# A change to a kernel

A Trainium2 kernel in Tile for eight cores. Each change is traced through the code before it is run; then its result is given, and at the end why.

## The inputs

From the reference program:

~~~python
D_MODEL = 1024
BATCH = 1
SEQ = 1024
DEPTH = 1
POOL_WIDTH = 512
POOL_WINDOWS = (2, 4, 8, 16)
N_POOL_GROUPS = len(POOL_WINDOWS)
POOL_GROUP = POOL_WIDTH // N_POOL_GROUPS
N_Q_HEADS = 8
N_KV_HEADS = 2
HEAD_DIM = 64
Q_GROUP = N_Q_HEADS // N_KV_HEADS
Q_WIDTH = N_Q_HEADS * HEAD_DIM
KV_WIDTH = N_KV_HEADS * HEAD_DIM
WINDOW = 128
BLOCK = 128
N_BRANCHES = 2
IN_WIDTH = POOL_WIDTH + Q_WIDTH + 2 * KV_WIDTH + N_BRANCHES * D_MODEL
D_FF = ((8 * D_MODEL + 3 * 256 - 1) // (3 * 256)) * 256
EPS = 1e-6
kernel_name = "hybrid_pool_swa_gated_encoder"
_drawn_inputs = setup_float32
def setup_float32(seed: int = 0) -> dict:
    key = jax.random.key(0)
    ks = jax.random.split(key, 16)
    f32 = jnp.float32
    def dense(k, shape, fan_in):
        return jax.random.normal(k, shape, f32) * (fan_in ** -0.5)
    def gain(k, shape):
        return 1.0 + 0.05 * jax.random.normal(k, shape, f32)
    return {
        "x": jax.random.normal(ks[0], (BATCH, SEQ, D_MODEL), f32),
        "norm_mix": gain(ks[1], (DEPTH, D_MODEL)),
        "w_in": dense(ks[2], (DEPTH, D_MODEL, IN_WIDTH), D_MODEL),
        "w_pool_group": dense(ks[3], (DEPTH, N_POOL_GROUPS, POOL_GROUP, POOL_GROUP), POOL_GROUP),
        "pool_scale": gain(ks[4], (DEPTH, POOL_WIDTH)),
        "sink": 0.5 * jax.random.normal(ks[5], (DEPTH, N_Q_HEADS), f32),
        "w_pool_branch": dense(ks[6], (DEPTH, POOL_WIDTH, D_MODEL), POOL_WIDTH),
        "w_attn_branch": dense(ks[7], (DEPTH, Q_WIDTH, D_MODEL), Q_WIDTH),
        "w_out": dense(ks[8], (DEPTH, D_MODEL, D_MODEL), D_MODEL),
        "norm_ffn": gain(ks[9], (DEPTH, D_MODEL)),
        "w_ffn_gate": dense(ks[10], (DEPTH, D_MODEL, D_FF), D_MODEL),
        "w_ffn_up": dense(ks[11], (DEPTH, D_MODEL, D_FF), D_MODEL),
        "w_ffn_down": dense(ks[12], (DEPTH, D_FF, D_MODEL), D_FF),
        "norm_final": gain(ks[13], (D_MODEL,)),
    }
def setup_float32(seed=0):
    import zlib
    import numpy as np
    out = dict(_drawn_inputs(seed))
    spreads = {}
    factors = {'sink': 8.0}
    for name, (base, spread) in spreads.items():
        noise = np.random.default_rng([zlib.crc32(name.encode()), seed]).standard_normal(out[name].shape)
        drawn = base * np.exp(spread * noise) if base else spread * noise
        out[name] = __import__('jax').numpy.asarray(drawn.astype(out[name].dtype))
    for name, factor in factors.items():
        out[name] = (out[name] * factor).astype(out[name].dtype)
    return out
def setup_inputs():
    return {k: jnp.asarray(v).astype(jnp.bfloat16) for k, v in setup_float32(0).items()}
~~~

## The kernel

This version passes the check below.

~~~python
import numpy as np
import ml_dtypes
import concourse.bass as bass
import concourse.tile as tile
from concourse import mybir
from concourse.libnrt import (
    PhysicalAddress,
    get_dma_mask_from_physical,
    logical_to_physical_core_id,
)
from concourse.kernels.custom_comms.operand import DstId, remote_transfer
from concourse.masks import make_identity
BF = mybir.dt.bfloat16
F32 = mybir.dt.float32
ACT = mybir.ActivationFunctionType
ALU = mybir.AluOpType
NODE = 128
EPS = 1e-6
NEG = -1.0e30
def input_shard_spec():
    h = "hbm"
    return {
        "w_pool_group": (None, h, None, None),
        "pool_scale": (None, h),
        "sink": (None, h),
        "w_pool_branch": (None, None, h),
        "w_attn_branch": (None, None, h),
        "w_out": (None, h, None),
        "w_ffn_gate": (None, None, h),
        "w_ffn_up": (None, None, h),
        "w_ffn_down": (None, h, None),
    }
def dist_table():
    out = np.zeros((8, 128, 2, 384), np.float32)
    a = np.arange(128)[:, None]
    c = np.arange(384)[None, :]
    ad = np.abs(a - c + 128)
    for r in range(8):
        for i in range(2):
            kpos = (r // 2 * 2 + i - 1) * 128 + c
            ok = (ad <= 128) & (kpos >= 0) & (kpos < 1024)
            out[r, :, i, :] = np.where(ok, -ad * 2.0 ** (-4 * (r % 2)), NEG)
    return out.astype(ml_dtypes.bfloat16)
def pool_tables():
    win = (2, 4, 8, 16)
    main = np.zeros((8, 128, 2, 2, 256), np.float32)
    halo = np.zeros((8, 32, 2, 256), np.float32)
    for r in range(8):
        pair, par = r // 2, r % 2
        for g in range(2):
            w = win[2 * par + g]
            for tl in range(256):
                t = 256 * pair + tl
                lo, hi = max(t - w // 2, 0), min(t + w // 2, 1024)
                for s in range(lo, hi):
                    sl = s - 256 * pair
                    v = 1.0 / (hi - lo) - (1.0 if s == t else 0.0)
                    if 0 <= sl < 256:
                        main[r, sl % 128, sl // 128, g, tl] = v
                    elif sl < 0:
                        halo[r, sl + 16, g, tl] = v
                    else:
                        halo[r, sl - 256 + 16, g, tl] = v
    return main.astype(ml_dtypes.bfloat16), halo.astype(ml_dtypes.bfloat16)
def _phys(arm, rank):
    chip = arm.logical - arm.logical % 8
    return logical_to_physical_core_id(chip + rank, arm.node_id_4 & 1, trn_type="TRN2")
def kernel(tc, ins, outs):
    nc = tc.nc
    out = outs[0]
    x = ins["x"][0].rearrange("(b p) d -> b p d", p=128)
    w_in = ins["w_in"][0].rearrange("(ko p) n -> p ko n", p=128)
    from contextlib import ExitStack
    with ExitStack() as es:
        sb = es.enter_context(tc.sbuf_pool(name="sb", bufs=1))
        work = es.enter_context(tc.sbuf_pool(name="work", bufs=2))
        pp = es.enter_context(tc.tile_pool(name="pp", bufs=8, space=bass.MemoryType.PSUM))
        es.enter_context(tc.manual_schedule())
        mixes = ExitStack()
        scp = mixes.enter_context(tc.sbuf_pool(name="scp", bufs=4))
        mx = mixes.enter_context(tc.sbuf_pool(name="mx", bufs=1))
        def ps(shape, dt=F32):
            return pp.tile(shape, dt, tag="ps", name="ps")
        pool_r = sb.tile([128, 2, 256], BF, name="pool_r")
        attn_r = [sb.tile([128, 2, 128], BF, name=f"attn_r{i}") for i in range(2)]
        o_r = [sb.tile([128, 512], BF, name=f"o_r{i}") for i in range(4)]
        f_r = [sb.tile([128, 512], BF, name=f"f_r{i}") for i in range(4)]
        gat = [None] + [sb.tile([128, 1024], BF, name=f"gat{r}") for r in range(1, 8)]
        xs = [sb.tile([128, 1024], BF, name=f"xs{j}") for j in range(4)]
        for arm in tc.SwitchCoreId([mybir.EngineType.SP], n=NODE):
            b0 = arm.logical % 8 // 2 * 2
            for j in (1, 2, 0, 3):
                nc.sync.dma_start(xs[j][:], x[(b0 + j + 7) % 8])
        grow = sb.tile([18, 128], BF, name="grow")
        nc.sync.dma_start(grow[0:8, :], ins["norm_mix"][0].rearrange("(ko p) -> ko p", p=128))
        nc.sync.dma_start(grow[8:16, :], ins["norm_ffn"][0].rearrange("(ko p) -> ko p", p=128))
        nc.sync.dma_start(grow[16:18, :], ins["pool_scale"][0].rearrange("(g p) -> g p", p=128))
        pid = nc.sync.partition_id()
        par = pid % 2
        queue = []
        def load(dst, src, cap=4):
            d = nc.sync.dma_start(dst, src)
            if cap and len(queue) >= cap:
                tc.add_manual_dep(
                    d.ins,
                    queue[-cap],
                    mybir.DependencyInfo(mybir.DependencyClass.Sync, mybir.DependencyReason.DATA),
                    reason="short load queue",
                )
            queue.append(d.ins.name)
        def load_k(dst, src, n, step, cap=4):
            for k in range(0, n, step):
                e = min(n, k + step)
                load(dst[:, k:e, :], src[:, k:e, :], cap)
        wq = mx.tile([128, 8, 256], BF, name="wq")
        load_k(wq, w_in[:, :, bass.ds(par * 256 + 512, 256)], 8, 4, 0)
        ms = sb.tile([128, 4, 2], F32, name="ms")
        cols = sb.tile([128, 18], F32, name="cols")
        gain1, gain2, pscale = cols[:, 0:8], cols[:, 8:16], cols[:, 16:18]
        cc = es.enter_context(
            tc.collective(
                replica_groups=[list(range(8))],
                shared_outs=[t[:] for t in (pool_r, *attn_r, *o_r, *f_r, *gat[1:])],
                sems=11 + 7,
            )
        )
        def swap(slot, dst, src, expected=2500):
            sem = cc.sems[slot]
            for arm in tc.SwitchCoreId([mybir.EngineType.Pool], n=NODE):
                pa = PhysicalAddress.from_phys(arm.pa.phys ^ 1)
                cc.remote_dma_fused(
                    [
                        remote_transfer(
                            dst_ids=[DstId(rid=pa.rid, pnc=pa.pnc)],
                            dma_engine_mask=0xFFFF,
                            remote_sem=sem.sem,
                            src=src,
                            dst=dst,
                        )
                    ]
                )
            cc.wait_inc(sem, 16, acquire=[dst], expected_ns=expected)
        ident = sb.tile([128, 128], BF, name="ident")
        make_identity(nc, ident[:])
        neg_half = sb.tile([128, 1], F32, name="neg_half")
        nc.vector.memset(neg_half[:], -0.5)
        qsc = sb.tile([128, 2], F32, name="qsc")
        for a in range(2):
            for m in range(2):
                nc.vector.memset(qsc[a * 64 : a * 64 + 64, m : m + 1], 0.125 * 2.0 ** (2 * m + a + 1))
        nc.vector.memset(ms[:, 0, 0:1], EPS)
        nc.vector.memset(ms[:, 3, 0:1], EPS)
        warm = sb.tile([128, 512], BF, name="warm")
        nc.vector.memset(warm[:], 0.0)
        pw_ = ps([128, 512])
        for _ in range(10):
            nc.tensor.matmul(pw_[:], warm[:, 0:128], warm[:], start=True, stop=True)
        d_tab = nc.inline_tensor(dist_table(), name="d_tab")
        mm_np, mh_np = pool_tables()
        mm_tab = nc.inline_tensor(mm_np, name="mm_tab")
        mh_tab = nc.inline_tensor(mh_np, name="mh_tab")
        wkv = mx.tile([128, 8, 128], BF, name="wkv")
        load(wkv[:, :, 0:64], w_in[:, :, bass.ds(par * 64 + 1024, 64)], 0)
        load(wkv[:, :, 64:128], w_in[:, :, bass.ds(par * 64 + 1152, 64)], 0)
        d_sb = mx.tile([128, 2, 384], BF, name="d_sb")
        load(d_sb[:], d_tab[bass.ds(pid, 1)].rearrange("o p i k -> p (o i) k"), 0)
        sinkb = sb.tile([128, 4], BF, name="sinkb")
        load(sinkb[:], ins["sink"][0:1, :].to_broadcast([128, 4]), 0)
        wz = mx.tile([128, 8, 256], BF, name="wz")
        load_k(wz, w_in[:, :, bass.ds(par * 256, 256)], 8, 4, 0)
        mm_sb = mx.tile([128, 2, 2, 256], BF, name="mm_sb")
        load(mm_sb[:], mm_tab[bass.ds(pid, 1)].rearrange("o p s g t -> p (o s) g t"), 0)
        mh_sb = mx.tile([32, 2, 256], BF, name="mh_sb")
        load(mh_sb[:], mh_tab[bass.ds(pid, 1)].rearrange("o p g t -> p (o g) t"))
        wgrp = sb.tile([128, 2, 128], BF, name="wgrp")
        load(wgrp[:], ins["w_pool_group"][0].rearrange("g c d -> c g d"), 0)
        gfin = sb.tile([128, 1024], BF, name="gfin")
        wg = [mx.tile([128, 8, 512], BF, name=f"wg{b}") for b in range(2)]
        for b in range(2):
            load_k(wg[b], w_in[:, :, bass.ds(par * 512 + 1280 + 1024 * b, 512)], 8, 2, 0)
        wbr = [sb.tile([128, 4, 512], BF, name=f"wbr{b}") for b in range(2)]
        for b, n in enumerate(("w_pool_branch", "w_attn_branch")):
            src = ins[n][0].rearrange("(h ko p) n -> h p ko n", p=128, ko=2)
            load(wbr[b][:, 0:2, :], src[bass.ds(par, 1)].rearrange("o p k n -> p (o k) n"))
            load(wbr[b][:, 2:4, :], src[bass.ds(1 - par, 1)].rearrange("o p k n -> p (o k) n"))
        wo = sb.tile([128, 4, 1024], BF, name="wo")
        load_k(wo, ins["w_out"][0].rearrange("(ko p) n -> p ko n", p=128), 4, 1)
        wgate = sb.tile([128, 8, 1408], BF, name="wgate")
        wup = sb.tile([128, 8, 1408], BF, name="wup")
        sg = ins["w_ffn_gate"][0].rearrange("(ko p) n -> p ko n", p=128)
        su = ins["w_ffn_up"][0].rearrange("(ko p) n -> p ko n", p=128)
        fgrp = [(0, 4), (4, 8), (8, 11)]
        for f0, f1 in fgrp:
            s = slice(f0 * 128, f1 * 128)
            load_k(wgate[:, :, s], sg[:, :, s], 8, 2)
            load_k(wup[:, :, s], su[:, :, s], 8, 2)
        load(gfin[:], ins["norm_final"][:].unsqueeze(0).to_broadcast([128, 1024]))
        uT = [mx.tile([128, 8, 128], BF, name=f"uT{j}") for j in range(4)]
        rstd = sb.tile([128, 4], F32, name="rstd")
        H = (slice(0, 512), slice(512, 1024))
        def stat_dve(src, acc):
            sq = work.tile([128, 512], BF, tag="sq", name="sq")
            nc.vector.tensor_tensor_reduce(sq[:], src, src, 1.0 / 1024, EPS, ALU.mult, ALU.add, acc)
        def stat_act(src, acc):
            sq = work.tile([128, 512], BF, tag="sqa", name="sqa")
            nc.scalar.activation(sq[:], src, ACT.Square, scale=1.0 / 32, accum_out=acc)
        def rsq(dst, a, b):
            nc.gpsimd.tensor_tensor(a, a, b, ALU.add)
            nc.gpsimd.tensor_tensor(dst, a, neg_half[:, 0:1], ALU.pow)
        def xT(xn):
            pts = [ps([128, 4, 128], BF), ps([128, 4, 128], BF)]
            for k in range(8):
                nc.tensor.transpose(pts[k // 4][:, k % 4, :], xn[:, k * 128 : (k + 1) * 128], ident[:])
            return pts
        def evac_dve(dst, pts, gain, n=0):
            nc.vector.tensor_tensor(
                dst[:, 4 * n : 4 * n + 4, :],
                pts[n][:],
                gain[:, 4 * n : 4 * n + 4].unsqueeze(2).to_broadcast([128, 4, 128]),
                ALU.mult,
            )
        def evac_act(dst, pts, gain):
            for k in range(4):
                nc.scalar.activation(dst[:, 4 + k, :], pts[1][:, k, :], ACT.Copy, scale=gain[:, 4 + k : 5 + k])
        def stats1(j):
            stat_dve(xs[j][:, H[0]], ms[:, j, 0:1])
            stat_act(xs[j][:, H[1]], ms[:, j, 1:2])
            rsq(rstd[:, j : j + 1], ms[:, j, 0:1], ms[:, j, 1:2])
        qT = mx.tile([128, 2, 256], BF, name="qT")
        def q_mm(pq, i):
            for m in range(2):
                for k in range(8):
                    nc.tensor.matmul(
                        pq[:, m, :],
                        wq[:, k, m * 128 : (m + 1) * 128],
                        uT[i + 1][:, k, :],
                        start=k == 0,
                        stop=k == 7,
                    )
        def norm1_t(j):
            xn = work.tile([128, 1024], BF, tag="xn", name="xn")
            nc.vector.tensor_scalar(xn[:], xs[j][:], rstd[:, j : j + 1], None, ALU.mult)
            return xT(xn)
        def norm1_e(j, pt):
            evac_dve(uT[j], pt, gain1)
            evac_act(uT[j], pt, gain1)
        def stats1_act(j):
            sq = work.tile([128, 1024], BF, tag="sqf", name="sqf")
            nc.scalar.activation(sq[:], xs[j][:], ACT.Square, scale=1.0 / 32, accum_out=ms[:, j, 1:2])
            rsq(rstd[:, j : j + 1], ms[:, j, 0:1], ms[:, j, 1:2])
        pq = [ps([128, 2, 128]), ps([128, 2, 128])]
        stats1(1)
        stats1(2)
        stats1_act(0)
        stats1_act(3)
        pgr = ps([128, 18], BF)
        nc.tensor.transpose(pgr[:], grow[:], ident[0:18, 0:18])
        t1 = norm1_t(1)
        nc.vector.tensor_copy(cols[:], pgr[:])
        t2 = norm1_t(2)
        norm1_e(1, t1)
        norm1_e(2, t2)
        q_mm(pq[0], 0)
        t0 = norm1_t(0)
        evac_dve(uT[0], t0, gain1, 0)
        evac_dve(uT[0], t0, gain1, 1)
        t3 = norm1_t(3)
        norm1_e(3, t3)
        q_mm(pq[1], 1)
        for i in range(2):
            for m in range(2):
                nc.scalar.activation(
                    qT[:, m, i * 128 : (i + 1) * 128], pq[i][:, m, :], ACT.Copy, scale=qsc[:, m : m + 1]
                )
        sink = sb.tile([128, 4], F32, name="sink")
        nc.gpsimd.tensor_copy(sink[:], sinkb[:])
        uh = mx.tile([128, 8, 32], BF, name="uh")
        nc.gpsimd.tensor_copy(uh[:, :, 0:16], uT[0][:, :, 112:128])
        nc.gpsimd.tensor_copy(uh[:, :, 16:32], uT[3][:, :, 0:16])
        kT = mx.tile([128, 512], BF, name="kT")
        vT = mx.tile([128, 512], BF, name="vT")
        pkv = [ps([128, 2, 128]), ps([128, 2, 128])]
        for j in (1, 0, 2, 3):
            for k in range(8):
                nc.tensor.matmul(
                    pkv[j // 2][:, j % 2, :], wkv[:, k, :], uT[j][:, k, :], start=k == 0, stop=k == 7
                )
        for j in range(2):
            js = slice(j * 256, j * 256 + 256)
            pk = pkv[j][:].rearrange("p j t -> p (j t)")
            nc.scalar.copy(kT[0:64, js], pk[0:64, :])
            nc.vector.tensor_copy(kT[64:128, js], pk[0:64, :])
            nc.scalar.copy(vT[64:128, js], pk[64:128, :])
        scs = {}
        rmax = [sb.tile([128, 4], F32, name=f"rmax{i}") for i in range(2)]
        def scores(i):
            for h in range(4):
                a, hh = h % 2, h // 2
                pt = ps([128, 384])
                nc.tensor.matmul(
                    pt[:],
                    qT[a * 64 : a * 64 + 64, hh, i * 128 : (i + 1) * 128],
                    kT[a * 64 : a * 64 + 64, i * 128 : i * 128 + 384],
                    start=True,
                    stop=True,
                )
                sc = scp.tile([128, 384], F32, tag="sc", name="sc")
                scs[i, h] = sc
                nc.vector.tensor_tensor_reduce(
                    sc[:], pt[:], d_sb[:, i, :], 2.0 ** -(h + 1), -3.0e38, ALU.add, ALU.max, rmax[i][:, h : h + 1]
                )
        probs = [mx.tile([128, 4, 384], BF, name=f"p{i}") for i in range(2)]
        sums = [sb.tile([128, 4], F32, name=f"sums{i}") for i in range(2)]
        nm = [sb.tile([128, 4], F32, name=f"nm{i}") for i in range(2)]
        es_ = [sb.tile([128, 4], F32, name=f"es{i}") for i in range(2)]
        rden = [sb.tile([128, 4], F32, name=f"rden{i}") for i in range(2)]
        def soft_a(i):
            nc.vector.tensor_tensor(nm[i][:], rmax[i][:], sink[:], ALU.max)
            nc.vector.tensor_tensor(es_[i][:], sink[:], nm[i][:], ALU.subtract)
            nc.vector.tensor_scalar(nm[i][:], nm[i][:], -1.0, None, ALU.mult)
            nc.scalar.activation(es_[i][:], es_[i][:], ACT.Exp)
            for h in range(4):
                nc.scalar.activation(
                    probs[i][:, h, :], scs[i, h][:], ACT.Exp, bias=nm[i][:, h : h + 1], accum_out=sums[i][:, h : h + 1]
                )
        def soft_b(i):
            nc.vector.tensor_tensor(sums[i][:], sums[i][:], es_[i][:], ALU.add)
            nc.vector.reciprocal(rden[i][:], sums[i][:])
            for h in range(4):
                nc.vector.tensor_scalar(probs[i][:, h, :], probs[i][:, h, :], rden[i][:, h : h + 1], None, ALU.mult)
        z = mx.tile([128, 2, 256], BF, name="z")
        zh = mx.tile([32, 256], BF, name="zh")
        def z_mm(b):
            pz = ps([128, 256])
            for k in range(8):
                nc.tensor.matmul(pz[:], uT[b + 1][:, k, :], wz[:, k, :], start=k == 0, stop=k == 7)
            nc.scalar.copy(z[:, b, :], pz[:])
        z_mm(0)
        scores(0)
        v = mx.tile([128, 4, 64], BF, name="v")
        pv = ps([128, 4, 64], BF)
        for b in range(4):
            nc.tensor.transpose(pv[:, b, :], vT[64:128, b * 128 : (b + 1) * 128], ident[64:128, 64:128])
        z_mm(1)
        soft_a(0)
        nc.vector.tensor_copy(v[:], pv[:])
        scores(1)
        pzh = ps([32, 256])
        for k in range(8):
            nc.tensor.matmul(pzh[:], uh[:, k, :], wz[:, k, :], start=k == 0, stop=k == 7)
        nc.scalar.copy(zh[:], pzh[:])
        soft_a(1)
        soft_b(0)
        th = {}
        def gates(b, i):
            pg = ps([128, 4, 128])
            for m in range(4):
                for k in range(8):
                    nc.tensor.matmul(
                        pg[:, m, :],
                        wg[b][:, k, m * 128 : (m + 1) * 128],
                        uT[i + 1][:, k, :],
                        start=k == 0,
                        stop=k == 7,
                    )
            t = mx.tile([128, 4, 128], BF, name=f"th{b}{i}")
            nc.scalar.activation(t[:], pg[:], ACT.Tanh, scale=0.5)
            th[b, i] = t
        attn_o = [sb.tile([128, 2, 128], BF, name=f"attn_o{i}") for i in range(2)]
        pTs = [mx.tile([128, 3, 2, 2, 128], BF, name=f"pT{i}") for i in range(2)]
        def p_T(i):
            for hh in range(2):
                pt = ps([128, 3, 2, 128], BF)
                for a in range(2):
                    for kb in range(3):
                        nc.tensor.transpose(
                            pt[:, kb, a, :], probs[i][:, hh * 2 + a, kb * 128 : (kb + 1) * 128], ident[:]
                        )
                if hh == 0:
                    nc.vector.tensor_copy(pTs[i][:, :, :, hh, :], pt[:])
                else:
                    nc.scalar.copy(pTs[i][:, :, :, hh, :], pt[:])
        def p_V(i):
            po = ps([128, 2, 128])
            for a in range(2):
                for kb in range(3):
                    nc.tensor.matmul(
                        po[a * 64 : a * 64 + 64, :, :],
                        v[:, i + kb, :],
                        pTs[i][:, kb, a, :, :],
                        start=kb == 0,
                        stop=kb == 2,
                    )
            nc.vector.tensor_copy(attn_o[i][:], po[:])
            swap(1 + i, attn_r[i][:], attn_o[i][:])
        mg = {}
        def branch(b, i):
            pb = ps([128, 4, 128])
            if b == 0:
                rhs = [pool_o[:, k, i * 128 : (i + 1) * 128] for k in range(2)]
                rhs += [pool_r[:, k, i * 128 : (i + 1) * 128] for k in range(2)]
            else:
                rhs = [attn_o[i][:, k, :] for k in range(2)] + [attn_r[i][:, k, :] for k in range(2)]
            for m in range(4):
                for k in range(4):
                    nc.tensor.matmul(
                        pb[:, m, :],
                        wbr[b][:, k, m * 128 : (m + 1) * 128],
                        rhs[k],
                        start=k == 0,
                        stop=k == 3,
                    )
            mg[b, i] = pb
        mT = {}
        ms_ = {}
        def gated(b, i):
            t = mx.tile([128, 4, 128], BF, name=f"mg{b}{i}")
            nc.vector.scalar_tensor_tensor(t[:], th[b, i][:], 1.0, mg[b, i][:], ALU.add, ALU.mult)
            ms_[b, i] = t
        def merge(i):
            mT[i] = mx.tile([128, 4, 128], BF, name=f"mT{i}")
            nc.vector.tensor_tensor(mT[i][:], ms_[0, i][:], ms_[1, i][:], ALU.add)
        hs = [sb.tile([128, 1024], F32, name=f"h{i}") for i in range(2)]
        ob = [sb.tile([128, 1024], BF, name=f"ob{i}") for i in range(2)]
        def w_out(i, ns=(0, 1)):
            for n in ns:
                pw = ps([128, 512])
                for k in range(4):
                    nc.tensor.matmul(pw[:], mT[i][:, k, :], wo[:, k, H[n]], start=k == 0, stop=k == 3)
                nc.scalar.activation(ob[i][:, H[n]], pw[:], ACT.Copy, scale=0.5)
                nc.vector.scalar_tensor_tensor(hs[i][:, H[n]], pw[:], 0.5, xs[i + 1][:, H[n]], ALU.mult, ALU.add)
                swap(3 + 2 * i + n, o_r[2 * i + n][:], ob[i][:, H[n]])
        ms2 = sb.tile([128, 2, 2], F32, name="ms2")
        rstd2 = sb.tile([128, 2], F32, name="rstd2")
        u2 = [sb.tile([128, 8, 128], BF, name=f"u2{i}") for i in range(2)]
        def sum_stats(hc, rcv, mst, dst):
            nc.vector.tensor_tensor(hc[:, H[0]], hc[:, H[0]], rcv[0][:], ALU.add)
            stat_dve(hc[:, H[0]], mst[:, 0:1])
            nc.vector.tensor_tensor(hc[:, H[1]], hc[:, H[1]], rcv[1][:], ALU.add)
            stat_act(hc[:, H[1]], mst[:, 1:2])
            rsq(dst, mst[:, 0:1], mst[:, 1:2])
        def norm2_a(i):
            sum_stats(hs[i], o_r[2 * i : 2 * i + 2], ms2[:, i, :], rstd2[:, i : i + 1])
        def norm2_x(i):
            xn = work.tile([128, 1024], BF, tag="xn", name="xn")
            r = rstd2[:, i : i + 1]
            nc.vector.tensor_scalar(xn[:, H[0]], hs[i][:, H[0]], r, None, ALU.mult)
            nc.scalar.activation(xn[:, H[1]], hs[i][:, H[1]], ACT.Copy, scale=r)
            return xn
        def norm2_b(i, xn):
            pt = xT(xn)
            evac_dve(u2[i], pt, gain2)
            evac_act(u2[i], pt, gain2)
        gates(0, 0)
        dT = mx.tile([128, 2, 256], BF, name="dT")
        pd = ps([128, 2, 256])
        for g in range(2):
            gs = slice(g * 128, (g + 1) * 128)
            for b in range(2):
                nc.tensor.matmul(pd[:, g, :], z[:, b, gs], mm_sb[:, b, g, :], start=b == 0, stop=False)
            nc.tensor.matmul(pd[:, g, :], zh[:, gs], mh_sb[:, g, :], start=False, stop=True)
        nc.vector.tensor_copy(dT[:], pd[:])
        p_T(0)
        pool_o = sb.tile([128, 2, 256], BF, name="pool_o")
        py = ps([128, 2, 256])
        for g in range(2):
            nc.tensor.matmul(py[:, g, :], wgrp[:, g, :], dT[:, g, :], start=True, stop=True)
            nc.scalar.activation(pool_o[:, g, :], py[:, g, :], ACT.Copy, scale=pscale[:, g : g + 1])
        swap(0, pool_r[:], pool_o[:])
        p_V(0)
        soft_b(1)
        gates(1, 0)
        p_T(1)
        branch(0, 0)
        gated(0, 0)
        p_V(1)
        branch(1, 0)
        gated(1, 0)
        merge(0)
        branch(0, 1)
        w_out(0)
        gates(0, 1)
        norm2_a(0)
        gated(0, 1)
        branch(1, 1)
        gates(1, 1)
        gated(1, 1)
        merge(1)
        x2 = norm2_x(0)
        w_out(1, (0,))
        norm2_b(0, x2)
        w_out(1, (1,))
        mixes.close()
        fp = es.enter_context(tc.sbuf_pool(name="fp", bufs=1, reuse_waits="tile"))
        wdn = fp.tile([128, 11, 1024], BF, name="wdn")
        sd = ins["w_ffn_down"][0].rearrange("(ko p) n -> p ko n", p=128)
        for f0, f1 in fgrp:
            load_k(wdn[:, f0:f1, :], sd[:, f0:f1, :], f1 - f0, 1)
        act = [fp.tile([128, 11, 128], BF, name=f"act{i}") for i in range(2)]
        def gate_up(i, g):
            f0, f1 = fgrp[g]
            nf = f1 - f0
            pgt = ps([128, nf, 128])
            pup = ps([128, nf, 128])
            for w, pt in ((wgate, pgt), (wup, pup)):
                for f in range(f0, f1):
                    for k in range(8):
                        nc.tensor.matmul(
                            pt[:, f - f0, :],
                            w[:, k, f * 128 : (f + 1) * 128],
                            u2[i][:, k, :],
                            start=k == 0,
                            stop=k == 7,
                        )
            t = work.tile([128, nf, 128], BF, tag="t", name="t")
            nc.scalar.activation(t[:], pgt[:], ACT.Tanh, scale=0.5)
            sg_ = work.tile([128, nf, 128], BF, tag="sg", name="sg")
            nc.vector.scalar_tensor_tensor(sg_[:], t[:], 1.0, pgt[:], ALU.add, ALU.mult)
            nc.vector.tensor_tensor(act[i][:, f0:f1, :], sg_[:], pup[:], ALU.mult)
        ms3 = sb.tile([128, 2, 2], F32, name="ms3")
        rstd3 = sb.tile([128, 2], F32, name="rstd3")
        fb = [fp.tile([128, 1024], BF, name=f"fb{i}") for i in range(2)]
        ys = [fp.tile([128, 1024], BF, name=f"y{i}") for i in range(2)]
        def down(i):
            for n in range(2):
                pw = ps([128, 512])
                for k in range(11):
                    nc.tensor.matmul(pw[:], act[i][:, k, :], wdn[:, k, H[n]], start=k == 0, stop=k == 10)
                nc.scalar.activation(fb[i][:, H[n]], pw[:], ACT.Copy, scale=0.5)
                nc.vector.scalar_tensor_tensor(hs[i][:, H[n]], pw[:], 0.5, hs[i][:, H[n]], ALU.mult, ALU.add)
                swap(7 + 2 * i + n, f_r[2 * i + n][:], fb[i][:, H[n]])
        def final(i):
            sum_stats(hs[i], f_r[2 * i : 2 * i + 2], ms3[:, i, :], rstd3[:, i : i + 1])
            nc.vector.tensor_tensor(hs[i][:, H[1]], hs[i][:, H[1]], gfin[:, H[1]], ALU.mult)
            r = rstd3[:, i : i + 1]
            nc.vector.scalar_tensor_tensor(ys[i][:, H[0]], hs[i][:, H[0]], r, gfin[:, H[0]], ALU.mult, ALU.mult)
            nc.scalar.activation(ys[i][:, H[1]], hs[i][:, H[1]], ACT.Copy, scale=r)
        def send(i):
            for arm in tc.SwitchCoreId([mybir.EngineType.Pool], n=2 * NODE):
                r = arm.logical % 8
                if r == 0 or r % 2 != i:
                    continue
                me = _phys(arm, r)
                tgt = _phys(arm, 0)
                mask = get_dma_mask_from_physical(me, tgt)
                pa = PhysicalAddress.from_phys(tgt)
                cc.remote_dma_fused(
                    [
                        remote_transfer(
                            dst_ids=[DstId(rid=pa.rid, pnc=pa.pnc)],
                            dma_engine_mask=mask,
                            remote_sem=cc.sems[10 + r].sem,
                            src=ys[i][:],
                            dst=gat[r][:],
                        )
                    ]
                )
        for g in range(3):
            gate_up(0, g)
            if g == 0:
                norm2_a(1)
            if g == 1:
                norm2_b(1, norm2_x(1))
        down(0)
        gate_up(1, 0)
        final(0)
        send(0)
        gate_up(1, 1)
        gate_up(1, 2)
        down(1)
        final(1)
        send(1)
        for arm in tc.SwitchCoreId([mybir.EngineType.Pool, mybir.EngineType.SP], n=2 * NODE):
            if arm.logical % 8 != 0:
                continue
            nc.sync.dma_start(out[0, 0:128, :], ys[0][:])
            for r in (2, 4, 6, 1, 3, 5, 7):
                n = bin(get_dma_mask_from_physical(_phys(arm, r), _phys(arm, 0))).count("1")
                cc.wait_inc(cc.sems[10 + r], n, acquire=[gat[r][:]], expected_ns=1500)
                nc.sync.dma_start(out[0, r * 128 : (r + 1) * 128, :], gat[r][:])
~~~

## The check

Each version is built for the chip and then run in the instruction-level simulator with its race detector on. The run must end, and the outputs must be finite and agree with the reference within bounds. A version can fail by a data race, a semaphore race, a deadlock, NaN or inf, wrong values, a read of memory that it has not written, or a refusal by the build. The simulator fills memory that was never written with NaN and refuses most reads of bytes that still belong to an earlier tile. Tile gives a tile its slot at its first write; tiles of one tag take their slots in the order in which the code first writes them, while other ready work may be reordered; a deadlock over slots is found when the kernel is built.

## Change 1, to the kernel above

~~~diff
--- before.py
+++ after.py
@@ -77,7 +77,7 @@
         pp = es.enter_context(tc.tile_pool(name="pp", bufs=8, space=bass.MemoryType.PSUM))
         es.enter_context(tc.manual_schedule())
         mixes = ExitStack()
-        scp = mixes.enter_context(tc.sbuf_pool(name="scp", bufs=4))
+        scp = mixes.enter_context(tc.sbuf_pool(name="scp", bufs=8))
         mx = mixes.enter_context(tc.sbuf_pool(name="mx", bufs=1))
         def ps(shape, dt=F32):
             return pp.tile(shape, dt, tag="ps", name="ps")
@@ -262,11 +262,11 @@
         norm1_e(2, t2)
         q_mm(pq[0], 0)
         t0 = norm1_t(0)
+        q_mm(pq[1], 1)
+        t3 = norm1_t(3)
         evac_dve(uT[0], t0, gain1, 0)
         evac_dve(uT[0], t0, gain1, 1)
-        t3 = norm1_t(3)
         norm1_e(3, t3)
-        q_mm(pq[1], 1)
         for i in range(2):
             for m in range(2):
                 nc.scalar.activation(
@@ -353,6 +353,8 @@
         soft_b(0)
         th = {}
         def gates(b, i):
+            gates_th(b, i, gates_mm(b, i))
+        def gates_mm(b, i):
             pg = ps([128, 4, 128])
             for m in range(4):
                 for k in range(8):
@@ -363,6 +365,8 @@
                         start=k == 0,
                         stop=k == 7,
                     )
+            return pg
+        def gates_th(b, i, pg):
             t = mx.tile([128, 4, 128], BF, name=f"th{b}{i}")
             nc.scalar.activation(t[:], pg[:], ACT.Tanh, scale=0.5)
             th[b, i] = t
@@ -376,10 +380,7 @@
                         nc.tensor.transpose(
                             pt[:, kb, a, :], probs[i][:, hh * 2 + a, kb * 128 : (kb + 1) * 128], ident[:]
                         )
-                if hh == 0:
-                    nc.vector.tensor_copy(pTs[i][:, :, :, hh, :], pt[:])
-                else:
-                    nc.scalar.copy(pTs[i][:, :, :, hh, :], pt[:])
+                nc.vector.tensor_copy(pTs[i][:, :, :, hh, :], pt[:])
         def p_V(i):
             po = ps([128, 2, 128])
             for a in range(2):
@@ -465,6 +466,7 @@
         py = ps([128, 2, 256])
         for g in range(2):
             nc.tensor.matmul(py[:, g, :], wgrp[:, g, :], dT[:, g, :], start=True, stop=True)
+        for g in range(2):
             nc.scalar.activation(pool_o[:, g, :], py[:, g, :], ACT.Copy, scale=pscale[:, g : g + 1])
         swap(0, pool_r[:], pool_o[:])
         p_V(0)
@@ -482,14 +484,14 @@
         gates(0, 1)
         norm2_a(0)
         gated(0, 1)
+        pg11 = gates_mm(1, 1)
         branch(1, 1)
-        gates(1, 1)
+        x2 = norm2_x(0)
+        gates_th(1, 1, pg11)
         gated(1, 1)
         merge(1)
-        x2 = norm2_x(0)
-        w_out(1, (0,))
         norm2_b(0, x2)
-        w_out(1, (1,))
+        w_out(1)
         mixes.close()
         fp = es.enter_context(tc.sbuf_pool(name="fp", bufs=1, reuse_waits="tile"))
         wdn = fp.tile([128, 11, 1024], BF, name="wdn")
@@ -498,6 +500,8 @@
             load_k(wdn[:, f0:f1, :], sd[:, f0:f1, :], f1 - f0, 1)
         act = [fp.tile([128, 11, 128], BF, name=f"act{i}") for i in range(2)]
         def gate_up(i, g):
+            gate_up_e(i, g, *gate_up_mm(i, g))
+        def gate_up_mm(i, g):
             f0, f1 = fgrp[g]
             nf = f1 - f0
             pgt = ps([128, nf, 128])
@@ -512,6 +516,10 @@
                             start=k == 0,
                             stop=k == 7,
                         )
+            return pgt, pup
+        def gate_up_e(i, g, pgt, pup):
+            f0, f1 = fgrp[g]
+            nf = f1 - f0
             t = work.tile([128, nf, 128], BF, tag="t", name="t")
             nc.scalar.activation(t[:], pgt[:], ACT.Tanh, scale=0.5)
             sg_ = work.tile([128, nf, 128], BF, tag="sg", name="sg")
@@ -555,12 +563,13 @@
                         )
                     ]
                 )
-        for g in range(3):
-            gate_up(0, g)
-            if g == 0:
-                norm2_a(1)
-            if g == 1:
-                norm2_b(1, norm2_x(1))
+        p0 = gate_up_mm(0, 0)
+        norm2_a(1)
+        gate_up_e(0, 0, *p0)
+        x2 = norm2_x(1)
+        gate_up(0, 1)
+        norm2_b(1, x2)
+        gate_up(0, 2)
         down(0)
         gate_up(1, 0)
         final(0)
~~~

### Trace

1. The diff, hunk by hunk.
 - `scp` goes from `bufs=4` to `bufs=8`: tag `sc`, `[128, 384]` F32.
 - `q_mm(pq[1], 1)` and `norm1_t(3)` move ahead of the two `evac_dve(uT[0], ...)`: tags `ps` and `xn`, tiles `uT`.
 - `gates` splits into `gates_mm` and `gates_th`: one `ps` tile, `th`.
 - `p_T` copies both halves on VectorE: `pTs`.
 - The two `pool_o` activations move after both `py` matmuls.
 - `gates_mm(1, 1)`, `branch(1, 1)`, `norm2_x(0)` and `gates_th` are reordered, and `w_out(1)` runs whole after `norm2_b(0, x2)`: swaps 5 and 6.
 - `gate_up` splits into `gate_up_mm` and `gate_up_e`.
 - `norm2_a(1)` and `norm2_x(1)` move around the first two groups.

2. SBUF growth. One `sc` slot is 384*4 = 1536 bytes. Four more slots add 6144 bytes per partition, which is not small in a kernel this full, so the total is formed in bytes.

3. Pool `sb`, the large tiles.
 - pool_r 1024, attn_r 1024, o_r 4096, f_r 4096, gat 14336, xs 8192: 32768.
 - grow 256, ident 256, warm 1024, wgrp 512, gfin 2048: 36864.
 - wbr 8192, wo 8192: 53248.
 - wgate and wup, each 8*1408*2 = 22528: 98304.
 - attn_o 1024, hs 8192, ob 4096, u2 4096, pool_o 1024: 116736.
 - The small statistics tiles hold 364 bytes, or 736 with 32-byte padding: 117472.

4. Pool `work` has two slots per tag: sq 1024, sqa 1024, xn 2048, sqf 2048, t 1024, sg 1024. That is 8192*2 = 16384, giving 133856.

5. Pool `mx`.
 - wq 4096, wkv 2048, d_sb 1536, wz 4096, mm_sb 2048, mh_sb 1024: 14848.
 - wg 16384, uT 8192: 39424.
 - qT 1024, uh 512, kT and vT 2048: 43008.
 - probs 6144, z 1024, zh 512, v 512: 51200.
 - th 4096, pTs 6144, mg 4096, mT 2048, dT 1024: 68608.
 The running sum is 202464.

6. With `scp` at 4*1536 = 6144 the total is 208608. With 8*1536 = 12288 it is 214752. The Trainium skill's SBUF page gives 224 KiB active per partition and about 208 KiB usable after the 16 KiB descriptor scratch: 229376 - 16384 = 212992. The old total lies 4384 below that; the new one lies 1760 above it. Even the unpadded small tiles (364) leave 214380, still 1388 above.

7. Could some of those bytes not coexist? `sb` and `work` are entered on `es` and stay open to the end. `scp` and `mx` are entered on `mixes` and stay open until `mixes.close()`. All four are open together, and the late tiles of `sb` and `work` sit in pools opened before `mx`. `fp` opens only after the close and needs 22528 + 5632 + 4096 + 4096 = 36352, which fits the returned space. Sharing could only come if the builder packed tiles by lifetime across tags within a pool. The documented rule is that one tag shares its `bufs` slots, while each distinct name here has its own tag. The suspicion stays open as a fault.

8. The norm1 reorder. First writes under tag `ps` now run pw_, pgr, t1 (2), t2 (2), pq[0], t0 (2), pq[1], t3 (2). The eighth is t0's first tile; its second takes a slot after `pw_`, which has only matmul accessors. pq[1] takes the next slot freed, that of `pgr`, read by `nc.vector.tensor_copy(cols[:], pgr[:])`, which is issued earlier. t3 needs the slots released by `norm1_e(1, t1)`, also earlier on VectorE and ScalarE. `q_mm(pq[1], 1)` reads `uT[2]`, written by `norm1_e(2, t2)` above it. No cycle.

9. Tag `xn` has two slots. The write for j=3 needs the j=2 tile released by t2's transposes, which PE runs before `q_mm(pq[0], 0)`. VectorE therefore does not wait on anything behind its own `evac_dve(uT[0], ...)`. `uh` and `pkv` read `uT[0]` and `uT[3]` later, after the evacuations.

10. `p_T` on VectorE reads one BF PSUM tile and writes SBUF, one PSUM input, which is legal. `pT` is still read by `p_V` after both copies. The split `py` loop reads each `py[:, g, :]` after its matmul and writes `pool_o` before `swap(0, ...)`.

11. The second gate block. `pg11` and the `branch(1, 1)` tile are live with at most the preceding `branch(0, 1)`, `w_out(0)` and `gates(0, 1)` tiles: six in all. `norm2_b` adds two, for eight. `gates_th(1, 1, pg11)` writes `th[1, 1]` before `gated(1, 1)` looks it up. `norm2_x(0)` needs `rstd2`, set by `norm2_a(0)` after swaps 3 and 4. Those swaps come earlier on every core, so the wait does not sit in front of its own send.

12. `w_out(1)` runs n=0 then n=1, so slots 5 and 6 keep their order, and both cores of a pair run it alike. `norm2_a(1)` follows both sends. `gate_up_mm(0, 0)` reads `u2[0]`, written by `norm2_b(0, x2)`. `p0` holds two slots and is read by `gate_up_e(0, 0, *p0)` before `gate_up(0, 1)` is traced. `norm2_b(1, x2)` uses the second `x2`, rebound by `norm2_x(1)`. `u2[1]` is first read in `gate_up(1, 0)`, later.

13. Weighing. Ordering, slots and names close in steps 8 to 12. The remaining fault is the space sum of step 6: 214752 bytes wanted against 212992, met at build time before any instruction runs. The doubt is whether the limit is exactly 208 KiB and whether the pools reserve every tag in full. On the printed sizes, the forecast is a refusal for lack of SBUF.

Verdict before the run: the build refuses it (chance of passing: 36 in 100).

### Result

The version was refused by the build.

~~~text
ValueError: Not enough space for pool "mx" with 67 kb per partition, max_allocated=0 in MemoryType.SB. There was 65.125 kb per partition left
Pool allocated at kernel.py:97
~~~

## Trying a fix

Step 6 found this shortage: `mx` wants step 5's 68608 bytes (67 kb), while 65.125 kb remain, 1920 short. `scp` at `bufs=8` sets it off. One 1536-byte slot fewer is insufficient; two fewer give 3072 and keep six, two above the original.

~~~diff
--- before.py
+++ after.py
@@ -78,5 +78,5 @@
         es.enter_context(tc.manual_schedule())
         mixes = ExitStack()
-        scp = mixes.enter_context(tc.sbuf_pool(name="scp", bufs=8))
+        scp = mixes.enter_context(tc.sbuf_pool(name="scp", bufs=6))
         mx = mixes.enter_context(tc.sbuf_pool(name="mx", bufs=1))
         def ps(shape, dt=F32):
~~~

Six slots leave 66688 + 3072 = 69760 bytes for the 68608 of `mx`, 1152 to spare. The third tile of `scores(1)` reuses a slot whose last reader, an `Exp` of `soft_a(0)`, is issued earlier. `fp` needs 36352 bytes, and closing `mixes` returns 77824. The reordered code now runs for the first time, but no point holds more than eight `ps` tiles, and each swap is sent before its result is needed. The remaining risk is an ordering fault. Chance of passing: 90 in 100.

The patched version passed the check.

The run confirms that six `sc` slots let the pools fit, and that the reordered code passes the check; the patched version was not run on a chip. The patch cures the fault for the check. It gives up two of the four `sc` slots that the change added, so the last two tiles of `scores(1)` reuse slots from `scores(0)`. No single reordering was tested alone.

## Why change 1 failed

Pools that are open together must fit in one partition, each tag taking its slots times its largest tile. The message bears that rule out: its 67 kb is exactly the sum of step 5. The Trainium skill's SBUF page gives the size, about 208 KiB usable. Before the change, `bufs=4` left 4224 bytes to spare beyond `mx`, and that margin protected the kernel. The reorderings add no SBUF tile and play no part in the refusal.

On a chip. The build refuses this version, so no program exists and nothing reaches a chip.

The trace in hindsight. The forecast was right, and step 6 decided it on the sums of steps 3 to 5. The three margins in step 6 are off by the same 160 bytes: "1760 above it" should be 1920, "4384 below that" should be 4224, and "still 1388 above" should be 1548. The printed tiles do recount to 117472 for `sb`, so the other 160 bytes lie in the limit or in a reservation that is not printed. Steps 6 and 7 rested on the approximate limit and on the assumption that every tag is reserved in full; the result settles both far enough. Steps 8 to 12 argue that the new orders close. The refused build did not reach a run of them, but the patched version keeps those orders and passed.

To carry over. When a change raises `bufs` of a pool, adds or enlarges a tile, or keeps a pool open longer in a kernel with nearly full SBUF, add up every pool open at the same time in bytes per partition, counting slots times the largest tile of each tag, and compare with about 208 KiB.
